# A change to a kernel

A Trainium2 kernel in Tile for eight cores. Each change is traced through the code before it is run; then its result is given, and at the end why.

## The inputs

From the reference program:

~~~python
D_MODEL = 1024
BATCH = 1
SEQ = 1024
DEPTH = 2
GRID_W = 64
CTX_LEN = 256
N_MIXERS = 2
D_FF = 4 * D_MODEL
N_MOD = 6
NORM_EPS = 1e-6
MLA_HEADS = 8
MLA_NOPE = 128
MLA_ROPE = 64
MLA_V = 128
MLA_Q_RANK = 384
MLA_KV_RANK = 256
ROPE_BASE = 10000.0
Q_BLOCK = 128
GLA_HEADS = 4
GLA_DK = D_MODEL // 2 // GLA_HEADS
GLA_DV = D_MODEL // GLA_HEADS
GLA_GATE_RANK = 16
GLA_TAU = 16.0
GLA_CHUNK = 64
kernel_name = 'hybrid_mla_gla_diffusion_trunk'
_drawn_inputs = setup_float32
def setup_float32(seed: int = 0) -> dict:
    key = jax.random.key(0)
    ks = jax.random.split(key, 32)
    D = D_MODEL
    n_a = (DEPTH + N_MIXERS - 1) // N_MIXERS
    n_b = DEPTH // N_MIXERS
    def nrm(k, shape, scale):
        return jax.random.normal(k, shape, jnp.float32) * scale
    return {
        'x': nrm(ks[0], (BATCH, SEQ, D), 1.0),
        'c': nrm(ks[1], (BATCH, D), 1.0),
        'ctx': nrm(ks[2], (BATCH, CTX_LEN, D), 1.0),
        'c_ctx': nrm(ks[3], (D,), 1.0),
        'ada_w': nrm(ks[4], (DEPTH, D, N_MOD * D), 0.5 * D ** -0.5),
        'ada_b': nrm(ks[5], (DEPTH, N_MOD * D), 0.02),
        'norm_g': 1.0 + nrm(ks[6], (DEPTH, 4, D), 0.02),
        'mlp_w1': nrm(ks[7], (DEPTH, D, D_FF), D ** -0.5),
        'mlp_w2': nrm(ks[8], (DEPTH, D_FF, D), D_FF ** -0.5),
        'mla_w_dq': nrm(ks[9], (n_a, D, MLA_Q_RANK), D ** -0.5),
        'mla_g_q': 1.0 + nrm(ks[10], (n_a, MLA_Q_RANK), 0.02),
        'mla_w_uq': nrm(ks[11], (n_a, MLA_Q_RANK, MLA_HEADS * (MLA_NOPE + MLA_ROPE)), MLA_Q_RANK ** -0.5),
        'mla_w_dkv': nrm(ks[12], (n_a, D, MLA_KV_RANK + MLA_ROPE), D ** -0.5),
        'mla_g_kv': 1.0 + nrm(ks[13], (n_a, MLA_KV_RANK), 0.02),
        'mla_w_ukv': nrm(ks[14], (n_a, MLA_KV_RANK, MLA_HEADS * (MLA_NOPE + MLA_V)), MLA_KV_RANK ** -0.5),
        'mla_w_o': nrm(ks[15], (n_a, MLA_HEADS * MLA_V, D), (MLA_HEADS * MLA_V) ** -0.5),
        'gla_w_q': nrm(ks[16], (n_b, D, GLA_HEADS * GLA_DK), D ** -0.5),
        'gla_w_k': nrm(ks[17], (n_b, D, GLA_HEADS * GLA_DK), D ** -0.5),
        'gla_w_v': nrm(ks[18], (n_b, D, GLA_HEADS * GLA_DV), D ** -0.5),
        'gla_w_r': nrm(ks[19], (n_b, D, GLA_HEADS * GLA_DV), D ** -0.5),
        'gla_w_gate1': nrm(ks[20], (n_b, 2, D, GLA_GATE_RANK), D ** -0.5),
        'gla_w_gate2': nrm(ks[21], (n_b, 2, GLA_GATE_RANK, GLA_HEADS * GLA_DK), GLA_GATE_RANK ** -0.5),
        'gla_b_gate': nrm(ks[22], (n_b, 2, GLA_HEADS * GLA_DK), 0.1),
        'gla_g_o': 1.0 + nrm(ks[23], (n_b, GLA_DV), 0.02),
        'gla_w_o': nrm(ks[24], (n_b, GLA_HEADS * GLA_DV, D), (GLA_HEADS * GLA_DV) ** -0.5),
    }
def setup_float32(seed=0):
    import zlib
    import numpy as np
    out = dict(_drawn_inputs(seed))
    spreads = {}
    factors = {'norm_g': 2.887, 'mla_g_q': 8.0, 'mla_g_kv': 6.382, 'gla_b_gate': 3.213, 'gla_g_o': 8.0}
    for name, (base, spread) in spreads.items():
        noise = np.random.default_rng([zlib.crc32(name.encode()), seed]).standard_normal(out[name].shape)
        drawn = base * np.exp(spread * noise) if base else spread * noise
        out[name] = jnp.asarray(drawn.astype(out[name].dtype))
    for name, factor in factors.items():
        out[name] = (out[name] * factor).astype(out[name].dtype)
    return out
def setup_inputs():
    return {k: jnp.asarray(v).astype(jnp.bfloat16) for k, v in setup_float32(0).items()}
~~~

## The kernel

This version passes the check below. Parts that the changes do not touch are left out, as marked.

~~~python
import numpy as np
import ml_dtypes
import concourse.bass as bass
from concourse import mybir
A8 = ("core_a", "core_b", "hbm")
bf = mybir.dt.bfloat16
f32 = mybir.dt.float32
u16 = mybir.dt.uint16
f16 = mybir.dt.float16
AF = mybir.ActivationFunctionType
Op = mybir.AluOpType
AX = mybir.AxisListType
GROUPS = [list(range(8))]
EPS = 1e-6
SC = (128 + 64) ** -0.5
def input_shard_spec():
    return {
        "x": (None, A8, None),
        "ctx": (None, A8, None),
        "ada_w": (None, None, A8),
        "ada_b": (None, A8),
        "mlp_w1": (None, None, A8),
        "mlp_w2": (None, A8, None),
        "mla_w_uq": (None, None, A8),
        "mla_w_ukv": (None, None, A8),
    }
def _consts():
    ident = np.eye(128, dtype=np.float32)
    ones = np.ones((128, 128), np.float32)
    r = np.arange(128)
    dup = (r[:, None] % 64 == r[None, :] % 64).astype(np.float32)
    upper = (r[None, :] >= r[:, None]).astype(np.float32)
    lower = (r[None, :] <= r[:, None]).astype(np.float32)
    sel = np.repeat((r < 64).astype(np.float32)[:, None], 256, axis=1)
    a = np.concatenate([ident, ones, dup, upper, lower], axis=1)
    t = np.arange(1024)
    inv = 10000.0 ** (-np.arange(0, 32, 2, dtype=np.float32) / 32)
    j = np.arange(64)
    pos = np.where((j // 32)[:, None] == 0, (t // 64)[None, :], (t % 64)[None, :]).astype(np.float32)
    ang = pos * inv[j % 16][:, None]
    sgn = np.where((j % 32) // 16 == 0, -1.0, 1.0)[:, None]
    cs = np.concatenate([np.cos(ang), np.sin(ang) * sgn], axis=0)
    cs = np.concatenate([cs, sel], axis=1)
    lt, gt = (r[:, None] < r[None, :]), (r[:, None] > r[None, :])
    blk = (r[:, None] // 32 == r[None, :] // 32)
    mid = (r[:, None] <= 63)
    g = [gt, gt & blk, lt, lt & blk, (~gt).astype(np.float32) - mid, lt.astype(np.float32) - mid]
    sc = [mid, ~mid, np.ones((128, 1)), r[:, None] // 32 == np.arange(4)[None, :]]
    g = np.concatenate([np.asarray(v, np.float32) for v in g + sc], axis=1)
    return a.astype(ml_dtypes.bfloat16), cs.astype(np.float16), np.ascontiguousarray(g).astype(np.float16)
def kernel(tc, ins, outs):
    nc = tc.nc
    V, A, G, T, SP = nc.vector, nc.scalar, nc.gpsimd, nc.tensor, nc.sync
    out = outs[0]
    ca_np, cs_np, cg_np = _consts()
    cg_d = nc.inline_tensor(cg_np, name="const_g")
    ca_d = nc.inline_tensor(ca_np, name="const_a")
    cs_d = nc.inline_tensor(cs_np, name="const_cs")
    SYNC = mybir.DependencyInfo(mybir.DependencyClass.Sync, mybir.DependencyReason.DATA)
    pid = SP.partition_id()
    def load(dst, src, after=None):
        i = SP.dma_start(out=dst, in_=src)
        if after is not None:
            tc.add_manual_dep(i.ins, after.ins.name, SYNC, reason="load order")
        return i
    def xchg(o, i, pat, kind):
        with tc.collective(replica_groups=GROUPS, shared_outs=[o], sems=1) as cc:
            (r,) = cc.sems
            inc = cc.remote_dma_broadcast_einops(o, i, remote_sem=r, **{kind: pat})
            cc.wait_inc(r, inc, acquire=[o])
    def mm(o, pairs):
        n = len(pairs)
        for idx, (l, r) in enumerate(pairs):
            last = T.matmul(o, lhsT=l, rhs=r, start=(idx == 0), stop=(idx == n - 1))
        return last
    with tc.sbuf_pool(name="wts", bufs=1) as W, tc.sbuf_pool(name="act", bufs=1) as P:
        ca = P.tile([128, 640], bf, name="ca")
        vecs = P.tile([128, 128], bf, name="vecs")
        xl = P.tile([128, 1024], bf, name="xl")
        xc = P.tile([32, 1024], bf, name="xc")
        V.memset(vecs[:], 0.0)
        vc0 = P.tile([16, 128], bf, name="vc0")
        SP.dma_start(out=vc0[0:8, :], in_=ins["c"][:, :].rearrange("o (k p) -> (o k) p", p=128))
        SP.dma_start(out=ca[:, 0:256], in_=ca_d[:, 0:256])
        SP.dma_start(out=xl[:], in_=ins["x"][0])
        SP.dma_start(out=xc[:], in_=ins["ctx"][0])
        A.dma_start(out=vc0[8:16, :], in_=ins["c_ctx"][:].rearrange("(k p) -> k p", p=128))
        A.dma_start(out=vecs[16:80, :], in_=ins["norm_g"][:, :, :].rearrange("d n (k p) -> (d n k) p", p=128))
        A.dma_start(out=vecs[80:92, :], in_=ins["ada_b"][:, :].rearrange("d (k p) -> (d k) p", p=128))
        A.dma_start(out=vecs[92:95, :], in_=ins["mla_g_q"][0].rearrange("(k p) -> k p", p=128))
        A.dma_start(out=vecs[95:97, :], in_=ins["mla_g_kv"][0].rearrange("(k p) -> k p", p=128))
        A.dma_start(out=vecs[97:99, :], in_=ins["gla_g_o"][0].rearrange("(k p) -> k p", p=128))
        A.preload_act_table_set("natural_log_exp_and_others")
        ada = [W.tile([128, 8, 1024], bf, name="ada0", tag="w16", bufs=4)]
        def load_ada(t, d, after=None):
            src = ins["ada_w"][d].rearrange("(k p) c -> p k c", p=128)
            for q in range(4):
                load(t[:, 2 * q:2 * q + 2, 0:768], src[:, 2 * q:2 * q + 2, :], after)
        load_ada(ada[0], 0)
        wdkv = W.tile([128, 8, 512], bf, name="wdkv", tag="w8a", bufs=2)
        wdq = W.tile([128, 8, 512], bf, name="wdq", tag="w8a", bufs=2)
        load(wdkv[:, :, 0:320], ins["mla_w_dkv"][0].rearrange("(k p) c -> p k c", p=128))
        csk = P.tile([128, 160], f16, name="csk")
        load(csk[:, 0:128], cs_d[:, bass.ds(pid * 128, 128)])
        load(csk[:, 128:160], cs_d[:, 1024:1056])
        wukv = W.tile([128, 2, 256], bf, name="wukv")
        wuq = W.tile([128, 3, 256], bf, name="wuq")
        idf = P.tile([128, 128], f32, name="idf")
        mgb = P.tile([128, 1024], f16, name="mgb")
        ident, ones, dup = ca[:, 0:128], ca[:, 128:256], ca[:, 256:384]
        eps = P.tile([128, 1], f32, name="eps")
        V.memset(eps[:], EPS)
        epsd = P.tile([128, 1], f32, name="epsd")
        V.memset(epsd[:], EPS / 256.0)
        one = P.tile([128, 1], f32, name="one")
        V.memset(one[:], 1.0)
        c80 = P.tile([128, 1], f32, name="c80")
        V.memset(c80[:], 80.0)
        def swap_cols(t_, base, kk):
            for b in range(4):
                G.tensor_copy(out=t_[:, 0:kk, base + 64 + 16 * b: base + 80 + 16 * b],
                              in_=t_[:, 0:kk, base + 16 * (b ^ 1): base + 16 * (b ^ 1) + 16])
        swap_cols(wdkv, 256, 8)
        V.tensor_copy(out=idf[:], in_=ident)
        xT = P.tile([128, 8, 160], f32, name="xT")
        vT = P.tile([128, 128], f32, name="vT")
        scT = P.tile([128, 8, 2], bf, name="scT")
        hT = P.tile([128, 8, 160], f16, name="hT")
        sq = P.tile([128, 8, 160], bf, name="sq")
        tmp = P.tile([128, 8, 160], f16, name="tmp", tag="yg", bufs=2)
        mods = [None, None]
        def ada_mm(d, adat, psp):
            ps = psp.tile([128, 512], f32, name="b")
            for k in range(8):
                for j in range(6):
                    T.matmul(ps[:, 2 * j:2 * j + 2], lhsT=adat[:, k, j * 128:(j + 1) * 128], rhs=scT[:, k, :],
                             start=(k == 0 and j == 0), stop=(k == 7), skip_group_check=True)
            return ps
        def ada_loc(d, ps):
            mloc = P.tile([128, 6, 2], f32, name=f"mloc{d}")
            ml_i = V.tensor_tensor(out=mloc[:], in0=ps[:, 0:12].rearrange("p (j v) -> p j v", v=2),
                            in1=vT[:, 80 + 6 * d:86 + 6 * d].unsqueeze(2).to_broadcast([128, 6, 2]), op=Op.add)
            return mloc, ml_i
        def make_mod(d, mloc):
            M = P.tile([128, 8, 12], f32, name=f"M{d}")
            xchg(M[:], mloc[:].rearrange("p j v -> p (j v)"), "R p f -> S p R f", "repeat")
            Mv = M[:].rearrange("p r (j v) -> p (r j) v", v=2)
            res = {}
            def g(n):
                o = 16 + d * 32 + n * 8
                return vT[:, o:o + 8].unsqueeze(2).to_broadcast([128, 8, 2])
            for nm, sl, n, add in (("s1", 1, 0, 1.0), ("g1", 2, 1, 0.0), ("s2", 4, 2, 1.0), ("g2", 5, 3, 0.0)):
                t_ = P.tile([128, 8, 2], f32, name=f"{nm}_{d}")
                V.scalar_tensor_tensor(out=t_[:], in0=Mv[:, sl * 8:sl * 8 + 8, :], scalar=add, in1=g(n),
                                       op0=Op.add, op1=Op.mult)
                res[nm] = t_
            res["b1"] = Mv[:, 0:8, :]
            res["b2"] = Mv[:, 24:32, :]
            mods[d] = res
        def rstd_from(psp, sqs, n, inv, dt=f32, div=1.0, fill=None):
            ps = psp.tile([128, 512], f32, name="b")
            lm = mm(ps[:, 0:n], [(ones, s) for s in sqs])
            if fill is not None:
                with tc.issue_after(lm.ins):
                    warm(psp, *fill)
            r = P.tile([128, 512], f32, name="rstd", bufs=2)
            A.activation(out=r[:, 0:n], in_=ps[:, 0:n], func=AF.Ln, scale=inv / (div * div), bias=(eps if div == 1.0 else epsd)[:, 0:1])
            if dt == f32:
                A.activation(out=r[:, 0:n], in_=r[:, 0:n], func=AF.Exp, scale=-0.5)
                return r
            rh = P.tile([128, 160], f16, name="rstdh", bufs=2)
            A.activation(out=rh[:, 0:n], in_=r[:, 0:n], func=AF.Exp, scale=-0.5)
            return rh
        def spread(src, n, mul=1.0):
            t_ = P.tile([128, 8, 160], f16, name="spread", bufs=3)
            G.tensor_scalar(out=t_[:, :, 0:128], in0=src[:, :, 0:1].to_broadcast([128, 8, 128]), scalar1=mul, scalar2=1.0,
                            op0=Op.mult, op1=Op.mult)
            if n > 128:
                G.tensor_scalar(out=t_[:, :, 128:160], in0=src[:, :, 1:2].to_broadcast([128, 8, 32]), scalar1=mul, scalar2=1.0,
                                op0=Op.mult, op1=Op.mult)
            return t_
        def post_part(ys, GB, yg, n):
            for c0, nch, y in ys:
                A.activation(out=sq[:, c0:c0 + nch, 0:n], in_=y, func=AF.Square)
                V.tensor_tensor(out=yg[:, c0:c0 + nch, 0:n], in0=y, in1=GB[:, c0:c0 + nch, 0:n], op=Op.mult)
        def resid(psp, yg, SB, BB, n):
            r = rstd_from(psp, [sq[:, c, 0:n] for c in range(8)], n, 1.0 / 1024, f16, 16.0, (sq[:, 0:512 // n, 0:n], 5))
            sq2 = P.tile([128, 8, 160], bf, name="sq2")
            xs = P.tile([128, 8, 160], f16, name="xs")
            for a, b in ((0, 4), (4, 8)):
# ... lines 191 to 203 left out
        def warm(psp, rhs, n, name="b", bufs=None):
            ps = psp.tile([128, 512], f32, name=name) if bufs is None else psp.tile([128, 512], f32, name=name, bufs=bufs)
            w = 1
            for d_ in rhs.shape[1:]:
                w *= d_
            for _ in range(n):
                T.matmul(ps[:, 0:w], lhsT=ident, rhs=rhs, start=True, stop=True)
        BANKS = [(0, 3), (3, 3), (6, 2)]
        wo = W.tile([128, 8, 1024], bf, name="wo", tag="w16", bufs=4)
        ada1 = W.tile([128, 8, 1024], bf, name="ada1", tag="w16", bufs=4)
        wm0 = W.tile([128, 8192], bf, name="wm0", tag="w16", bufs=4)
        w1 = wm0[:, 0:4096].rearrange("p (k c) -> p k c", k=8)
        w2 = wm0[:, 4096:8192].rearrange("p (k c) -> p k c", k=4)
        orv = P.tile([128, 8, 160], bf, name="orv")
        with tc.sbuf_pool(name="mla", bufs=1, reuse_waits="tile") as MP:
            csq = MP.tile([128, 1280], f16, name="csq")
            qT = MP.tile([128, 1280], f16, name="qT")
            qrT = MP.tile([128, 1280], f16, name="qrT")
            KT = MP.tile([128, 1280], f16, name="KT")
            Vt = MP.tile([128, 10, 128], bf, name="Vt")
            ckr = MP.tile([128, 8, 3, 160], f16, name="ckr")
            cqr = MP.tile([128, 8, 3, 160], f16, name="cqr")
            ckT = MP.tile([128, 3, 160], f16, name="ckT")
            cqT = MP.tile([128, 3, 160], f16, name="cqT")
            with tc.psum_pool(name="psA", bufs=8) as ps:
                pv = ps.tile([128, 1024], bf, name="b")
                T.transpose(pv[:, 0:16], vc0[:], ident[0:16, 0:16])
                cT = P.tile([128, 16], f32, name="cT")
                V.tensor_copy(out=cT[:], in_=pv[:, 0:16])
                sg = MP.tile([128, 16], f32, name="sg")
# ... lines 234 to 239 left out
                pxl = ps.tile([128, 1024], bf, name="b")
                pxc = ps.tile([128, 1024], bf, name="b")
# ... lines 242 to 249 left out
                pv = ps.tile([128, 1024], bf, name="b")
# ... lines 251 to 257 left out
                load(csq[:], cs_d[:, :], mloc0[1])
                with tc.issue_after(mloc0[1].ins):
                    V.tensor_tensor(out=tmp[:], in0=xT[:], in1=r0_[:, 0:160].unsqueeze(1).to_broadcast([128, 8, 160]), op=Op.mult)
                warm(ps, ada[0][:, 7, 0:512], 4)
# ... lines 262 to 264 left out
                for c in range(8):
# ... lines 266 to 270 left out
                    else:
                        A.activation(out=hT[:, c, 128:160], in_=tmp[:, c, 128:160], func=AF.Identity, scale=sc_[:, c, 1:2],
                                     bias=bi_[:, c, 1:2])
                with tc.issue_after(lastg.ins):
                    swap_cols(wuq, 128, 3)
                pk = ps.tile([128, 512], f32, name="b")
                for m in range(3):
                    mm(pk[:, m * 160:(m + 1) * 160], [(wdkv[:, k, m * 128:(m + 1) * 128], hT[:, k, :]) for k in range(8)])
                sqk = MP.tile([128, 3, 160], bf, name="sqk", bufs=2)
                A.activation(out=sqk[:, 0:2, :], in_=pk[:, 0:320].rearrange("p (m t) -> p m t", m=2), func=AF.Square)
                krs = MP.tile([128, 160], f16, name="krs")
                V.tensor_tensor(out=krs[:], in0=pk[:, 320:480], in1=csk[:], op=Op.mult)
                rk = rstd_from(ps, [sqk[:, 0, :], sqk[:, 1, :]], 160, 1.0 / 256)
                pkr = ps.tile([128, 512], f32, name="b")
# ... lines 285 to 288 left out
                V.tensor_copy(out=ckT[:, 2, :], in_=pkr[:, 0:160])
                xchg(ckr[:], ckT[:], "R p m t -> S p R m t", "repeat")
                pq = ps.tile([128, 512], f32, name="b")
                for m in range(3):
                    mm(pq[:, m * 160:(m + 1) * 160], [(wdq[:, k, m * 128:(m + 1) * 128], hT[:, k, :]) for k in range(8)])
                sqq = MP.tile([128, 3, 160], bf, name="sqk", bufs=2)
# ... lines 295 to 299 left out
                warm(ps, cqT[:], 4)
                xchg(cqr[:], cqT[:], "R p m t -> S p R m t", "repeat")
                GB1, SB2, BB2 = spread(mods[0]["g1"][:], 160, 1 / 16), spread(mods[0]["s2"][:], 160), spread(mods[0]["b2"], 160)
                BLK = [(0, lambda t_, k: t_[:, 0:4, k, 0:128], 512), (512, lambda t_, k: t_[:, 4:8, k, 0:128], 512),
                       (1024, lambda t_, k: t_[:, 0:8, k, 128:160], 256)]
                for o0, f, n in BLK:
                    pb = ps.tile([128, 512], f32, name="b")
                    mm(pb[:, 0:n], [(wukv[:, k, 0:128], f(ckr, k)) for k in range(2)])
                    A.copy(out=KT[:, o0:o0 + n], in_=pb[:, 0:n])
                ckc = MP.tile([128, 2, 256], f16, name="ckc")
                for k in range(2):
                    G.tensor_copy(out=ckc[:, k, :].rearrange("p (r t) -> p r t", r=8), in_=ckr[:, :, k, 128:160])
                for j0, j1 in ((0, 4), (4, 8), (8, 10)):
                    pb = ps.tile([128, 512], f32, name="b")
# ... lines 314 to 317 left out
                for o0, f, n in BLK:
                    pb = ps.tile([128, 512], f32, name="b")
                    mm(pb[:, 0:n], [(wuq[:, k, 0:128], f(cqr, k)) for k in range(3)])
                    A.mul(out=qT[:, o0:o0 + n], in_=pb[:, 0:n], mul=SC)
                    pb = ps.tile([128, 512], f32, name="b")
# ... lines 323 to 328 left out
            def load_mlp(d, w1t, w2t, after):
                s1 = ins["mlp_w1"][d].rearrange("(k p) c -> p k c", p=128)
                s2 = ins["mlp_w2"][d].rearrange("(k p) c -> p k c", p=128)
                for q in range(2):
                    load(w1t[:, 4 * q:4 * q + 4, :], s1[:, 4 * q:4 * q + 4, :], after)
                for q in range(2):
                    load(w2t[:, 2 * q:2 * q + 2, :], s2[:, 2 * q:2 * q + 2, :], after)
            load_mlp(0, w1, w2, lastV)
            load_ada(ada1, 1, lastV)
            wk = W.tile([128, 8, 512], bf, name="wk", tag="w8a", bufs=2)
            wq = W.tile([128, 8, 512], bf, name="wq", tag="w8a", bufs=2)
            wv = W.tile([128, 8, 1024], bf, name="wv", tag="w16", bufs=4)
            wr = W.tile([128, 8, 1024], bf, name="wr", tag="w16", bufs=4)
            wgo = W.tile([128, 8, 1024], bf, name="wgo", tag="w16", bufs=4)
            wg1 = W.tile([128, 8, 48], bf, name="wg1")
            cg = W.tile([128, 775], f16, name="cg")
            load(cg[:], cg_d[:, :], lastV)
            wg2 = W.tile([64, 2, 512], bf, name="wg2")
            def load_nm(t_, nm, nq, after):
                src = ins[nm][0].rearrange("(k p) c -> p k c", p=128)
                s = 8 // nq
                for q in range(nq):
                    load(t_[:, s * q:s * q + s, :], src[:, s * q:s * q + s, :], after)
# ... lines 352 to 354 left out
            oT = MP.tile([128, 8, 160], bf, name="oT")
            with tc.psum_pool(name="psB", bufs=1) as ps:
                st_ = {}
                def scores(i):
                    lat = i < 8
                    qs = slice(i * 128, (i + 1) * 128)
                    S = ps.tile([128, 1536], f32, name="S", bufs=2)
# ... lines 362 to 368 left out
                    mx = MP.tile([128, 1], f32, name="mx", bufs=3)
                    V.tensor_reduce(out=mx[:], in_=S[:, 0:nk], axis=AX.X, op=Op.max, negate=True)
                    p = MP.tile([128, 1280], bf, name="p", bufs=3)
                    rs = MP.tile([128, 1], f32, name="rs", bufs=4)
# ... lines 373 to 375 left out
                def transposes(i):
                    p, rs, nj = st_[i]
                    pT = MP.tile([128, 1280], bf, name="pT", bufs=2)
                    for h0 in range(0, nj, 5):
                        h1 = min(nj, h0 + 5)
                        pp = ps.tile([128, 1024], bf, name="pt", bufs=2)
                        for j in range(h0, h1):
                            T.transpose(pp[:, (j - h0) * 128:(j - h0 + 1) * 128], p[:, j * 128:(j + 1) * 128], ident)
                        eng = V.tensor_copy if h0 == 0 else A.copy
                        eng(out=pT[:, h0 * 128:h1 * 128], in_=pp[:, 0:(h1 - h0) * 128])
                    return pT
                def pv_mul(i, pT, po):
                    p, rs, nj = st_[i]
                    ri = MP.tile([128, 1], f32, name="ri", bufs=3)
                    V.reciprocal(out=ri[:], in_=rs[:])
                    mm(po, [(pT[:, j * 128:(j + 1) * 128], Vt[:, (j if nj > 2 else 8 + j), :]) for j in range(nj)])
                    on = MP.tile([128, 128], bf, name="on", bufs=5)
                    A.activation(out=on[:], in_=po, func=AF.Copy, scale=ri[:, 0:1])
                    return on
                def out_t(idx, ons):
                    pot = ps.tile([128, 1024], bf, name="pt", bufs=2)
                    for j, on in enumerate(ons):
                        T.transpose(pot[:, j * 128:(j + 1) * 128], on[:], ident)
                    n = len(ons)
                    pv_ = pot[:, 0:n * 128]
                    if idx[0] >= 8:
                        V.tensor_copy(out=oT[:, :, 128:160], in_=pv_.rearrange("p (r t) -> p r t", r=8))
                    else:
                        V.tensor_copy(out=oT[:, idx[0]:idx[0] + n, 0:128], in_=pv_.rearrange("p (i t) -> p i t", i=n))
# ... lines 405 to 420 left out
                warm(ps, oT[:, 5:8, :], 5, "pt", 2)
            xchg(orv[:], oT[:], "R p S t -> S p R t", "rearrange")
        def mlp_f(BP, d, n, w1t, mid):
            hgt = BP.tile([128, 10240], f16, name="hg", tag="big", bufs=2)
            hg = hgt[:, 0:64 * n].rearrange("p (q r c t) -> p q r c t", q=4, r=8, c=2)
            fT = BP.tile([128, 4, 8, 160], bf, name="fT")
            with tc.collective(replica_groups=GROUPS, shared_outs=[hg[:, q] for q in range(4)], sems=4) as cc:
                incs = [cc.remote_dma_broadcast_einops(hg[:, q], hT[:, 2 * q:2 * q + 2, 0:n], remote_sem=cc.sems[q],
                                                       repeat="R p c t -> S p R c t") for q in range(4)]
                with tc.psum_pool(name=f"psN{d}", bufs=1) as ps:
                    mid(ps)
                    warm(ps, hT[:, 6:8, 0:n], 8, "w", 1)
                with tc.psum_pool(name=f"psM{d}", bufs=8) as ps:
                    pf = [[ps.tile([128, 512], f32, name="b") for m in range(4)] for b in range(2)]
                    for q in range(4):
                        cc.wait_inc(cc.sems[q], incs[q], acquire=[hg[:, q]])
                        for b in range(2):
                            for m in range(4):
# ... lines 439 to 442 left out
                    def act2(o, p, i):
                        w = p.shape[1]
                        rl = BP.tile([128, 512], bf, name="rl", bufs=4)
                        if i % 4 < 3:
                            A.activation(out=rl[:, 0:w], in_=p, func=AF.Relu)
                        else:
                            V.tensor_scalar(out=rl[:, 0:w], in0=p, scalar1=0.0, scalar2=None, op0=Op.max)
                        rv = rl[:, 0:w].rearrange("p (r t) -> p r t", r=o.shape[1])
                        V.tensor_tensor(out=o, in0=rv, in1=rv, op=Op.mult)
# ... lines 452 to 454 left out
                    if n > 128:
                        for m in range(4):
                            pc = ps.tile([128, 512], f32, name="b")
# ... lines 458 to 461 left out
        def mlp_y0(BP, fT, w2t, post):
            yp = BP.tile([128, 10240], bf, name="yp", tag="big", bufs=2)
            yr = BP.tile([128, 10240], bf, name="yr", tag="big", bufs=2)
            def view(t_, c0, nch):
                return t_[:, c0 * 1280:(c0 + nch) * 1280].rearrange("p (s c t) -> p s c t", s=8, c=nch)
            with tc.collective(replica_groups=GROUPS, shared_outs=[view(yr, *g) for g in BANKS], sems=3) as cc, \
                    tc.psum_pool(name="psY0", bufs=8) as ps:
                incs = []
                for gi, (c0, nch) in enumerate(BANKS):
                    yv = view(yp, c0, nch)
                    for c in range(nch):
                        for r0, nr, t0, t1 in ((0, 4, 0, 128), (4, 4, 0, 128), (0, 8, 128, 160)):
                            py = ps.tile([128, 512], f32, name="b")
# ... lines 475 to 479 left out
                            eng(out=yv[:, r0:r0 + nr, c, t0:t1], in_=py[:, 0:w].rearrange("p (r t) -> p r t", r=nr))
                    incs.append(cc.remote_dma_broadcast_einops(view(yr, c0, nch), yv, remote_sem=cc.sems[gi],
                                                               rearrange="R p S c t -> S p R c t"))
                for gi, (c0, nch) in enumerate(BANKS):
                    yv = view(yr, c0, nch)
                    cc.wait_inc(cc.sems[gi], incs[gi], acquire=[yv])
                    pb = ps.tile([128, 512], f32, name="b")
                    mm(pb[:, 0:nch * 160], [(ident, yv[:, r, :, :]) for r in range(8)])
                    post(ps, c0, nch, pb[:, 0:nch * 160].rearrange("p (c t) -> p c t", t=160))
        YB = [(0, 512), (512, 256), (768, 256)]
        def mlp_y1(BP, fT, w2t, post, pre):
            yp = BP.tile([128, 10240], bf, name="yp", tag="big", bufs=2)
            yr = BP.tile([128, 10240], bf, name="yr", tag="big", bufs=2)
            def view(t_, c0, n):
                return t_[:, c0 * 8:(c0 + n) * 8].rearrange("p (s c) -> p s c", s=8)
            with tc.collective(replica_groups=GROUPS, shared_outs=[view(yr, *g) for g in YB], sems=3) as cc, \
                    tc.psum_pool(name="psY1", bufs=8) as ps:
                incs = []
                for gi, (c0, n) in enumerate(YB):
                    yv = view(yp, c0, n)
                    step = 512 // n
                    for s in range(0, 8, step):
                        py = ps.tile([128, 512], f32, name="b")
# ... lines 503 to 505 left out
                        eng(out=yv[:, s:s + step, :], in_=py[:].rearrange("p (s c) -> p s c", s=step))
                    incs.append(cc.remote_dma_broadcast_einops(view(yr, c0, n), yv, remote_sem=cc.sems[gi],
                                                               rearrange="R p S c -> S p R c"))
                pre(ps)
                for gi, (c0, n) in enumerate(YB):
                    yv = view(yr, c0, n)
                    cc.wait_inc(cc.sems[gi], incs[gi], acquire=[yv])
                    pb = ps.tile([128, 512], f32, name="b")
                    mm(pb[:, 0:n], [(ident, yv[:, r, :]) for r in range(8)])
                    post(ps, gi, c0, n, pb[:, 0:n])
        with tc.psum_pool(name="psC", bufs=8) as ps:
            yg = P.tile([128, 8, 160], f16, name="yg", tag="yg", bufs=2)
            for c0, nch in BANKS:
                pb = ps.tile([128, 512], f32, name="b")
# ... lines 520 to 525 left out
        BP = bpool.__enter__()
# ... lines 527 to 538 left out
        yg = P.tile([128, 8, 160], f16, name="yg", tag="yg", bufs=2)
        mlp_y0(BP, fT, w2, lambda ps, c0, nch, pb: post_part([(c0, nch, pb)], GB2, yg, 160))
        with tc.psum_pool(name="psD", bufs=8) as ps:
            resid(ps, yg, SB1, BB1, 160)
        wm1 = W.tile([128, 8192], bf, name="wm1", tag="w16", bufs=4)
# ... lines 544 to 548 left out
        with tc.sbuf_pool(name="gla", bufs=1, reuse_waits="tile") as Q:
            hg33 = Q.tile([64, 160], bf, name="hg33")
            V.memset(hg33[:], 1.0)
            aT = Q.tile([128, 8, 128], bf, name="aT")
            G.memset(aT[:], 0.0)
            ktok = Q.tile([128, 640], bf, name="ktok")
            vl = Q.tile([128, 1024], bf, name="vl")
            vc = Q.tile([128, 256], bf, name="vc")
            qd = Q.tile([128, 512], bf, name="qd")
            kd = Q.tile([128, 512], bf, name="kd")
            Es = Q.tile([128, 2, 16], f32, name="Es")
            qt = Q.tile([128, 8, 128], bf, name="qt")
            kt = Q.tile([128, 8, 128], bf, name="kt")
            Us = [Q.tile([128, 8, 130 + 2 * l], f32, name=f"Us{l}") for l in range(2)]
            Ur = [Q.tile([128, 8, 130 + 2 * l], f32, name=f"Ur{l}") for l in range(2)]
            ss = Q.tile([128, 8, 256], bf, name="ss")
            sr = Q.tile([128, 8, 256], bf, name="sr")
            rc = Q.tile([128, 1024], f32, name="rc")
            rsil = Q.tile([128, 1024], bf, name="rsil")
            with tc.psum_pool(name="psE", bufs=1) as ps:
                def bank():
                    return ps.tile([128, 512], f32, name="b", bufs=4)
                def wide():
                    return ps.tile([128, 1024], f32, name="z", bufs=2)
# ... lines 573 to 575 left out
                A.copy(out=hg33[32:48, :], in_=ph[32:48, 0:160])
                with tc.issue_after(lph.ins):
                    warm(ps, hT[:, 6:8, :], 4, "b", 4)
                hl, hc = (lambda k: hT[:, k, 0:128]), (lambda k: hT[:, k, 128:160])
                g = []
                for d in range(2):
# ... lines 582 to 585 left out
                    za = Q.tile([128, 640], f32, name="za", bufs=2)
# ... lines 587 to 589 left out
                    g_ = Q.tile([128, 640], f16, name=f"g{d}")
                    V.scalar_tensor_tensor(out=g_[:], in0=z[:, 0:640], scalar=0.0, in1=za[:], op0=Op.min, op1=Op.subtract)
                    g.append(g_)
                with tc.issue_after(zlast.ins):
                    pb = bank()
                    mm(pb[:], [(hl(k), wk[:, k, :]) for k in range(8)])
# ... lines 596 to 604 left out
                def v_lat(hh):
                    pb = bank()
                    mm(pb[:], [(hl(k), wv[:, k, hh * 512:(hh + 1) * 512]) for k in range(8)])
                    (V.tensor_copy if hh == 0 else A.copy)(out=vl[:, hh * 512:(hh + 1) * 512], in_=pb[:])
                psc = bank()
                ke = []
                for d in range(2):
# ... lines 612 to 614 left out
                    E = Q.tile([128, 640], bf, name="E", bufs=2)
                    A.activation(out=E[:], in_=z[:, 0:640], func=AF.Exp, scale=1 / 16)
                    k_ = Q.tile([128, 640], bf, name=f"ke{d}")
                    V.tensor_tensor(out=k_[:], in0=ktok[:], in1=E[:], op=Op.mult)
                    ke.append(k_)
                    for h in range(4):
                        mm(psc[:, 16 * d + 3 * h:16 * d + 3 * h + 3], [(g[d][:, h * 128:(h + 1) * 128], cg[:, 768:771])])
                    lastd = mm(psc[:, 16 * d + 12:16 * d + 16], [(g[d][:, 512:640], cg[:, 771:775])])
                v_lat(0)
                A.activation(out=Es[:].rearrange("p d e -> p (d e)"), in_=psc[:, 0:32], func=AF.Exp, scale=1 / 16)
                EsL = Es[:, :, 0:12].rearrange("p d (h e) -> p h d e", e=3)
                EsC = Es[:, :, 12:16].rearrange("p d h -> p h d")
                for v in range(2):
                    G.tensor_copy(out=Us[0][:].rearrange("p (h v) c -> p h v c", v=2)[:, :, v, 128:130], in_=EsC)
                    G.tensor_copy(out=Us[1][:].rearrange("p (h v) c -> p h v c", v=2)[:, :, v, 128:130], in_=EsL[:, :, :, 2])
                    for d in range(2):
                        G.tensor_copy(out=Us[1][:].rearrange("p (h v) c -> p h v c", v=2)[:, :, v, 130 + d:131 + d], in_=EsL[:, :, d, d:d + 1])
                for l in range(2):
                    UV = Us[l][:, :, 0:128].bitcast(bf).rearrange("p (h v) (d c) -> p h d v c", v=2, d=2)
                    for h in range(4):
                        pb = bank()
                        for d in range(2):
                            if l == 0:
                                lu = mm(pb[:, 256 * d:256 * d + 256], [(ke[d][32 * h:32 * h + 32, 512:640], vc[32 * h:32 * h + 32, :])])
                            else:
                                mm(pb[:, 256 * d:256 * d + 256], [(ke[d][:, h * 128:(h + 1) * 128], vl[:, h * 256:(h + 1) * 256])])
                        eng = A.copy if h % 2 else V.tensor_copy
                        eng(out=UV[:, h], in_=pb[:].rearrange("p (d v c) -> p d v c", d=2, v=2))
                    if l == 0:
                        with tc.issue_after(lu.ins):
                            v_lat(1)
                with tc.collective(replica_groups=GROUPS, shared_outs=[Ur[0][:], Ur[1][:]], sems=2) as cc:
                    incs = [cc.remote_dma_broadcast_einops(Ur[l][:], Us[l][:], remote_sem=cc.sems[l], rearrange="R p S f -> S p R f")
                            for l in range(2)]
                    Eb = {}
                    for d in range(2):
                        pb = bank()
                        for h in range(4):
                            mm(pb[:, h * 128:(h + 1) * 128], [(g[d][:, h * 128:(h + 1) * 128], cg[:, 512 + 128 * d:640 + 128 * d])])
                        for sg_ in (1.0, -1.0):
                            e_ = Q.tile([128, 512], bf, name="Eb", bufs=4)
                            A.activation(out=e_[:], in_=pb[:], func=AF.Exp, scale=sg_ / 16)
                            Eb[d, sg_] = e_
                    pr = wide()
                    def r_mm(hh):
                        for e in range(4 * hh, 4 * hh + 4):
                            mm(pr[:, e * 128:(e + 1) * 128], [(wr[:, k, e * 128:(e + 1) * 128], hl(k)) for k in range(8)])
                    def sig(hh):
                        x_ = rc[:, hh * 512:(hh + 1) * 512]
                        A.activation(out=x_, in_=pr[:, hh * 512:(hh + 1) * 512], func=AF.Relu, bias=c80[:, 0:1])
                        A.activation(out=x_, in_=x_, func=AF.Exp, scale=-1.0, bias=c80[:, 0:1])
                        A.activation(out=x_, in_=x_, func=AF.Ln, bias=one[:, 0:1])
                        A.activation(out=x_, in_=x_, func=AF.Exp, scale=-1.0)
                    r_mm(0)
                    sig(0)
                    pb = bank()
                    for m in range(4):
                        mm(pb[:, m * 128:(m + 1) * 128], [(wq[:, k, m * 128:(m + 1) * 128], hl(k)) for k in range(8)])
                    A.mul(out=qd[:], in_=pb[:], mul=128.0 ** -0.5)
                    pb = bank()
                    for m in range(4):
                        mm(pb[:, m * 128:(m + 1) * 128], [(wk[:, k, m * 128:(m + 1) * 128], hl(k)) for k in range(8)])
                    A.copy(out=kd[:], in_=pb[:])
                    r_mm(1)
                    def qk_decay(eng, d):
                        sg_ = 1.0 if d == 0 else -1.0
                        for t_, src, e_ in ((qt, qd, Eb[d, sg_]), (kt, kd, Eb[d, -sg_])):
                            eng.tensor_tensor(out=t_[:, 4 * d:4 * d + 4, :].rearrange("p h t -> p (h t)"), in0=src[:], in1=e_[:], op=Op.mult)
                    st = [None, None]
                    for l in range(2):
                        cc.wait_inc(cc.sems[l], incs[l], acquire=[Ur[l][:]])
                        UV = Ur[l][:, :, 0:128].bitcast(bf).rearrange("p r (d c) -> p r d c", d=2)
                        for i in range(8):
                            for d in range(2):
                                r = i if d == 0 else 7 - i
                                if l == 1:
                                    sd, sc_ = ss[:, r, d * 128:(d + 1) * 128], Ur[1][:, r, 130 + d:131 + d]
                                    if d == 0:
                                        lss = A.activation(out=sd, in_=st[d], func=AF.Copy, scale=sc_)
                                    else:
                                        G.tensor_scalar(out=sd, in0=st[d], scalar1=sc_, scalar2=1.0, op0=Op.mult, op1=Op.mult)
                                    warm(ps, ss[:, r, d * 128:(d + 1) * 128], 2, "b", 4)
                                    if i == 7:
                                        continue
                                elif i == 0:
                                    st[d] = UV[:, r, d, :]
                                    continue
                                sn = Q.tile([128, 128], f32, name=f"st{d}", bufs=8)
                                lst = V.scalar_tensor_tensor(out=sn[:], in0=st[d], scalar=Ur[l][:, r, 128 + d:129 + d],
                                                       in1=UV[:, r, d, :], op0=Op.mult, op1=Op.add)
                                st[d] = sn[:]
                with tc.issue_after(lss.ins):
                    sig(1)
                with tc.issue_after(lst.ins):
                    qk_decay(V, 0)
                    qk_decay(V, 1)
                    for d in range(2):
                        pa = bank()
                        for h in range(4):
                            mm(pa[:, h * 128:(h + 1) * 128], [(kt[:, 4 * d + h, :], qt[:, 4 * d + h, :])])
                        V.copy_predicated(out=aT[:, 4 * d:4 * d + 4, :],
                                          mask=ca[:, 384 + 128 * d:512 + 128 * d].bitcast(u16).unsqueeze(1).to_broadcast([128, 4, 128]),
                                          data=pa[:].rearrange("p (h t) -> p h t", h=4))
                    prv = pr[:].rearrange("p (h v t) -> p v h t", v=2, t=128)
                    for v in range(2):
                        for hh in range(2):
                            V.scalar_tensor_tensor(out=rsil[:].rearrange("p (h v t) -> p v h t", v=2, t=128)[:, v, 2 * hh:2 * hh + 2], in0=prv[:, v, 2 * hh:2 * hh + 2], scalar=vT[:, 97 + v:98 + v],
                                                   in1=rc[:].rearrange("p (h v t) -> p v h t", v=2, t=128)[:, v, 2 * hh:2 * hh + 2], op0=Op.mult, op1=Op.mult)
                po = wide()
                def out_mm(e, l, r, first=False):
                    T.matmul(po[:, e * 128:(e + 1) * 128], lhsT=l, rhs=r, start=first, stop=False, skip_group_check=True)
                for e in range(8):
                    h, vh = e // 2, e % 2
                    lv = vl[:, h * 256 + vh * 128:h * 256 + (vh + 1) * 128]
                    out_mm(e, lv, aT[:, h, :], e % 4 == 0)
                    out_mm(e, lv, aT[:, 4 + h, :])
                warm(ps, aT[:, 0:4, :], 3, "b", 4)
                xchg(sr[:], ss[:], "R p S f -> S p R f", "rearrange")
                sqo = Q.tile([128, 8, 128], bf, name="sqo")
                yv = Q.tile([128, 1024], bf, name="yv")
                ygl = Q.tile([128, 8, 128], bf, name="ygl")
                pn = bank()
                rn = P.tile([128, 512], f32, name="rstd", bufs=2)
                rnh = Q.tile([128, 512], bf, name="rnh")
                for hh in range(2):
                    sl = slice(hh * 512, hh * 512 + 512)
                    for e in range(hh * 4, hh * 4 + 4):
                        out_mm(e, sr[:, e, 0:128], qt[:, e // 2, :])
                        out_mm(e, sr[:, e, 128:256], qt[:, 4 + e // 2, :])
                    A.activation(out=sqo[:, hh * 4:hh * 4 + 4, :].rearrange("p e t -> p (e t)"), in_=po[:, sl], func=AF.Square)
                    V.tensor_tensor(out=yv[:, sl], in0=po[:, sl], in1=rsil[:, sl], op=Op.mult)
                    if hh == 0:
                        warm(ps, sqo[:, 0:4, :], 3, "b", 4)
                    for h in range(2 * hh, 2 * hh + 2):
                        mm(pn[:, h * 128:(h + 1) * 128], [(ones, sqo[:, 2 * h, :]), (ones, sqo[:, 2 * h + 1, :])])
                A.activation(out=rn[:], in_=pn[:], func=AF.Ln, scale=1 / 256, bias=eps[:, 0:1])
                warm(ps, sqo[:, 4:8, :], 3, "b", 4)
                warm(ps, yv[:, 512:1024], 4, "b", 4)
                A.activation(out=rnh[:], in_=rn[:], func=AF.Exp, scale=-0.5)
                for hh in range(2):
                    V.tensor_tensor(out=ygl[:, hh * 4:hh * 4 + 4, :].rearrange("p (h v) t -> p h v t", v=2),
                                    in0=yv[:, hh * 512:hh * 512 + 512].rearrange("p (h v t) -> p h v t", v=2, t=128),
                                    in1=rnh[:, hh * 256:hh * 256 + 256].rearrange("p (h t) -> p h t", h=2).unsqueeze(2).to_broadcast([128, 2, 2, 128]),
                                    op=Op.mult)
                yg = P.tile([128, 8, 160], f16, name="yg", tag="yg", bufs=2)
                for hh in range(2):
                    pb = bank()
                    for m in range(4):
                        c = hh * 4 + m
                        mm(pb[:, m * 128:(m + 1) * 128], [(wgo[:, e, c * 128:(c + 1) * 128], ygl[:, e, :]) for e in range(8)])
                    post_part([(hh * 4, 4, pb[:].rearrange("p (c t) -> p c t", c=4))], GB3, yg, 128)
        with tc.psum_pool(name="psE3", bufs=4) as ps:
            resid(ps, yg, SB3, BB3, 128)
        bpool = tc.sbuf_pool(name="mlp1", bufs=1, reuse_waits="tile")
        BP = bpool.__enter__()
        xtm = BP.tile([128, 1024], f32, name="xtm")
        of = BP.tile([128, 1024], bf, name="of")
        ygt = BP.tile([128, 1024], f32, name="ygt")
        def token_major(ps):
            for hh in range(2):
                pb = ps.tile([128, 512], f32, name="b")
                for m in range(4):
                    T.transpose(pb[:, m * 128:(m + 1) * 128], xT[:, hh * 4 + m, 0:128], idf[:])
                A.copy(out=xtm[:, hh * 512:(hh + 1) * 512], in_=pb[:])
        dgs = BP.tile([128, 8, 128], f16, name="dgs")
        for c in range(8):
            G.tensor_scalar(out=dgs[:, c, :], in0=ident, scalar1=mods[1]["g2"][:, c, 0:1], scalar2=1.0, op0=Op.mult, op1=Op.mult)
        def gain_rows(ps):
            for hh in range(2):
                pb = ps.tile([128, 512], f32, name="b", bufs=4)
                mm(pb[:], [(ones, dgs[:, 4 * hh:4 * hh + 4, :])])
                A.copy(out=mgb[:, hh * 512:(hh + 1) * 512], in_=pb[:])
        fT, _ = mlp_f(BP, 1, 128, w1b, gain_rows)
        s2 = BP.tile([128, 4], f32, name="s2")
        def fin(ps, gi, c0, n, pb):
            sc = BP.tile([128, 512], bf, name="sc", bufs=2)
            A.activation(out=sc[:, 0:n], in_=pb, func=AF.Square, accum_out=s2[:, gi:gi + 1])
            V.tensor_tensor(out=ygt[:, c0:c0 + n], in0=pb, in1=mgb[:, c0:c0 + n], op=Op.mult)
        mlp_y1(BP, fT, w2b, fin, token_major)
        rt = BP.tile([128, 1], f32, name="rt")
        V.reduce_sum(out=rt[:], in_=s2[:, 0:3], axis=AX.X)
        A.activation(out=rt[:], in_=rt[:], func=AF.Ln, scale=1 / 1024, bias=eps[:, 0:1])
        A.activation(out=rt[:], in_=rt[:], func=AF.Exp, scale=-0.5)
        if True:
            for hh in range(2):
                sl = slice(hh * 512, (hh + 1) * 512)
                V.scalar_tensor_tensor(out=of[:, sl], in0=ygt[:, sl], scalar=rt[:, 0:1], in1=xtm[:, sl], op0=Op.mult, op1=Op.add)
            ogt = BP.tile([128, 10240], bf, name="og", tag="big", bufs=2)
            og = ogt[:, 0:8192].rearrange("p (a c) -> p a c", a=8)
            xchg(og, of[:], "R p f -> S p R f", "repeat")
            SP.dma_start(out=out[0].rearrange("(r p) f -> p r f", p=128), in_=og)
        bpool.__exit__(None, None, None)
~~~

## The check

Each version is built for the chip and then run in the instruction-level simulator with its race detector on. The run must end, and the outputs must be finite and agree with the reference within bounds. A version can fail by a data race, a semaphore race, a deadlock, NaN or inf, wrong values, a read of memory that it has not written, or a refusal by the build. The simulator fills memory that was never written with NaN and refuses most reads of bytes that still belong to an earlier tile. Tile gives a tile its slot at its first write; tiles of one tag take their slots in the order in which the code first writes them, while other ready work may be reordered; a deadlock over slots is found when the kernel is built.

## Change 1, to the kernel above

~~~diff
--- before.py
+++ after.py
@@ -2,6 +2,7 @@
 import ml_dtypes
 import concourse.bass as bass
 from concourse import mybir
+from concourse.libnrt import PhysicalAddress, get_dma_mask_from_physical, logical_to_physical_core_id
 A8 = ("core_a", "core_b", "hbm")
 bf = mybir.dt.bfloat16
 f32 = mybir.dt.float32
@@ -801,6 +802,15 @@
                 V.scalar_tensor_tensor(out=of[:, sl], in0=ygt[:, sl], scalar=rt[:, 0:1], in1=xtm[:, sl], op0=Op.mult, op1=Op.add)
             ogt = BP.tile([128, 10240], bf, name="og", tag="big", bufs=2)
             og = ogt[:, 0:8192].rearrange("p (a c) -> p a c", a=8)
-            xchg(og, of[:], "R p f -> S p R f", "repeat")
-            SP.dma_start(out=out[0].rearrange("(r p) f -> p r f", p=128), in_=og)
+            with tc.collective(replica_groups=GROUPS, shared_outs=[og], sems=1) as cc:
+                for arm in tc.SwitchCoreId([mybir.EngineType.Pool, mybir.EngineType.SP]):
+                    rank = arm.logical % 8
+                    cores = [logical_to_physical_core_id(arm.logical - rank + r, arm.node_id_4) for r in range(8)]
+                    to = PhysicalAddress.from_phys(cores[0], node_id=arm.node_id_4)
+                    masks = [get_dma_mask_from_physical(c_, cores[0]) for c_ in cores]
+                    cc.remote_dma(og[:, rank, :], of[:], remote_sem=cc.sems[0], pid=to.pnc, routing_id=to.rid,
+                                  dma_engine_mask=masks[rank])
+                    if rank == 0:
+                        cc.wait_inc(cc.sems[0], sum(bin(m_).count("1") for m_ in masks), acquire=[og])
+                        SP.dma_start(out=out[0].rearrange("(r p) f -> p r f", p=128), in_=og)
         bpool.__exit__(None, None, None)
~~~

### Trace

1. The diff by hunk.
 - Hunk 1 imports `PhysicalAddress`, `get_dma_mask_from_physical` and `logical_to_physical_core_id`. No memory is touched.
 - Hunk 2 removes `xchg(og, of[:], "R p f -> S p R f", "repeat")` and the unconditional `SP.dma_start(out=out[0]..., in_=og)`.
 - It adds a collective with `shared_outs=[og]`, `sems=1`, and a per-core switch over Pool and SP. Each arm sends `of[:]` to `og[:, rank, :]` at `cores[0]`. Only the arm with `rank == 0` waits and stores `out`.
 - Buffers are `of`, `og` (tag "big", bufs 2) and DRAM `out`. No PSUM bank changes.

2. Space and slots. `ogt` keeps its shape [128, 10240] bf16, 20480 bytes per partition, and tag "big". In the order of the `BP.tile` calls, the tag's tiles in this pool are `hgt` (f16, 20480 B), `yp`, `yr`, `og`. With two slots, og follows an earlier tile of the tag. That order is unchanged, so no new slot cycle arises from it.

3. Could a peer write into core 0's `og` while core 0's `yp` is still being sent? In `mlp_y1` the sends from `yp` are `cc.remote_dma_broadcast_einops(view(yr, c0, n), yv, ...)`. Core 0's `og` is declared in `shared_outs=[og]` over the full GROUPS, as it was inside `xchg`. The same declaration carries readiness to the peers, and the group is still all eight. The Trainium skill does not say how that readiness is signalled; the declaration is present, and it names the whole of og.

4. Shapes and destinations. `og` is `ogt[:, 0:8192]` as [128, 8, 1024]. `og[:, rank, :]` is [128, 1024], and `of` is [128, 1024] bf16.
 - Rank 0 writes elements 0 to 1023 of each partition.
 - Rank 3 writes 3072 to 4095.
 - Rank 7 writes 7168 to 8191.

 The eight slices are disjoint and cover all 8192 elements. Dtypes are equal, so no cast is asked. Partition is dim 0 on both sides, as the Trainium skill's SBUF page requires of an access pattern.

5. Does the old layout agree with the new one? The pattern "R p f -> S p R f" placed sender R at index R of `og` on every receiver. The new index is `arm.logical % 8`. For logical 0, 3 and 7 the rank is 0, 3 and 7, and `arm.logical - rank + r` spans 0 to 7. The store `out[0].rearrange("(r p) f -> p r f", p=128)` reads block r as tokens 128r to 128r+127, which matches the 128 rows of x held by core r, if rank order matches the earlier collective's order. Every printed exchange uses the same GROUPS list, 0 to 7.

6. Semaphore count on core 0. Sender r uses `masks[r]`, computed from (cores[r], cores[0]). The wait is `sum(bin(m_).count("1") for m_ in masks)`, over the same eight masks computed with the same target. If each engine in the mask adds one, the total is exactly the wait, and a wait for the full total cannot be met by a subset of senders. Core 0's own send is counted as masks[0]. The Trainium skill's DMA page describes each participating engine posting a +1 after its data. It also describes plain HWDGE padding to 16, but that is for local copies; for the masked remote form it states no rule.

7. Could core 0 read `og` before it has landed? The wait has `acquire=[og]` and the SP store reads `og` after it within the same arm. All eight increments are covered, so the store is ordered behind the data, with Tile carrying the dependence from the acquire to SP; both engines are in the switch's list.

8. Is `of` ready at each sender? Both halves are written by `V.scalar_tensor_tensor(out=of[:, sl], ...)` before the switch: hh = 0 covers 0 to 511, hh = 1 covers 512 to 1023. `of[:]` is read after them by a Tile-tracked instruction. Ranks 1 to 7 have no wait on receipt, and they receive nothing: their semaphore stays 0. No wait there can hang.

9. Waits removed with the old block: the receive wait in `xchg` on each core, and with it the local consumer of `og`. Ranks 1 to 7 now have no reader of `og`, so nothing there lacks a wait.

10. Who writes `out` on each core? Before, `SP.dma_start(out=out[0]...)` ran on all eight, each writing 1024 × 1024 elements.
 - First trip, rank 0: the condition holds, and out gets every row.
 - Middle trip, rank 3: the condition is false; the arm holds only the remote send.
 - Last trip, rank 7: the same as rank 3.

 `out = outs[0]` appears nowhere else in the printed body as a destination. Its final write is the only one.

11. Does rank 0's store also fill the other cores' outputs? The target is rank 0's `out[0]`, the operand given to that core's kernel; no routing id or peer address is attached to this store. It addresses one buffer. The printed file has `input_shard_spec` but no output shard specification, and the earlier version wrote the whole of `out` on each core, which fits a replicated output. If each core has its own copy, seven copies keep the never-written fill, which is NaN.

12. Counter-question: could the comparison take only the first core's copy? The printed lines do not settle that. The deliberate `if rank == 0` suggests its author held that view. The statement of the check speaks of outputs that must be finite and names no single core.

13. Weighing. Addresses, shapes, counts and the ordering on rank 0 close. The remaining fault is in coverage: ranks 1 to 7 leave `out` unwritten on every schedule. If their outputs are inspected, the first sign would be NaN in an output rather than wrong finite values. A pass needs only rank 0's output to be inspected; the riskiest access is then the eight remote sends into `og`, closed by the full-total `cc.wait_inc(..., acquire=[og])`. The forecast is NaN in the unwritten outputs, with considerable doubt about which copies are compared.

Verdict before the run: it produces NaN or inf (chance of passing: 45 in 100).

### Result

The version passed the check.

## Why change 1 passed

A near version read memory that it had not written, or went out of bounds:

~~~text
concourse.bass_interp.WorkerFailure: Worker process crashed during simulation: 2 (exit code 1), 3 (exit code 1), 4 (exit code 1), 5 (exit code 1), 6 (exit code 1), 7 (exit code 1), 8 (exit code 1)
Worker 2 raised RuntimeError: Attempt to read data for sbuf tensor og_2734 (id: 263) accessed memory that's potentially conflicting with
- yp_2538 (line 492, id: 257)
(The other workers' errors are in this exception's `raised`, and on stderr.)
~~~

From that version to this one:

~~~diff
--- before.py
+++ after.py
@@ -804,5 +804,5 @@
             og = ogt[:, 0:8192].rearrange("p (a c) -> p a c", a=8)
             with tc.collective(replica_groups=GROUPS, shared_outs=[og], sems=1) as cc:
-                for arm in tc.SwitchCoreId([mybir.EngineType.Pool]):
+                for arm in tc.SwitchCoreId([mybir.EngineType.Pool, mybir.EngineType.SP]):
                     rank = arm.logical % 8
                     cores = [logical_to_physical_core_id(arm.logical - rank + r, arm.node_id_4) for r in range(8)]
@@ -813,4 +813,4 @@
                     if rank == 0:
                         cc.wait_inc(cc.sems[0], sum(bin(m_).count("1") for m_ in masks), acquire=[og])
-            SP.dma_start(out=out[0].rearrange("(r p) f -> p r f", p=128), in_=og)
+                        SP.dma_start(out=out[0].rearrange("(r p) f -> p r f", p=128), in_=og)
         bpool.__exit__(None, None, None)
~~~

The riskiest place is the read of `og` on cores that receive nothing. Only core 0 is sent data: every arm targets `cores[0]`. In the new code the sole read, `SP.dma_start(out=out[0]...)`, stands inside `if rank == 0:` beside `cc.wait_inc(cc.sems[0], ..., acquire=[og])`.

As called here, `wait_inc` executes nothing itself; it makes this core's later accesses of `og` wait for the announced count. In rank 0's arm the store therefore waits for the increments of all eight masks, and the eight slices `og[:, rank, :]` cover the 8192 elements it reads. SP joins the switch's engine list because the store is now issued in an arm.

The near version had the store after the switch, on every core. Its message names workers 2 to 8, each likely one of the seven non-zero ranks: seven crashes, one core spared. Worker 2's read of `og` met bytes of `yp`, which shares tag "big" with `bufs=2`. `yp` was the slot's earlier tile, and nothing had written `og` there.

Skipping `out` on seven cores passed, so this check did not require those copies; which copies it compares is not printed.

On a chip. No chip run of this version is shown, and a pass in the simulator leaves that open.

The trace in hindsight. Step 13 went wrong. Step 11 says, on the condition that each core has its own copy, that "seven copies keep the never-written fill, which is NaN"; step 13 made that the forecast, though nothing printed says that every core's `out` is compared. Step 12 had admitted that the printed lines do not settle it. The code leaned the other way: `if rank == 0` around both the wait and the only store marks a design that delivers one full result on core 0, and the sends to `cores[0]` alone, which step 1 lists, fit it.

Step 7 reached the right conclusion and the right line: `wait_inc` only declares the count, and the dependence that Tile carries from `acquire=[og]` is what holds the store. Step 9 saw that ranks 1 to 7 "have no reader of `og`", which is the real protection, yet it did not say that a store left after the switch would read `yp`'s bytes there. Step 8's conclusion that those ranks do not hang holds, but its "their semaphore stays 0" is false. Where arms announce different totals on one slot, the join pads the other arms up to the largest, so a wait after the join or at the end of the kernel is met on ranks 1 to 7 too.

To carry over. When a broadcast to all cores becomes a gather to one core, check that every read of the gathered buffer sits in that core's arm, since the other cores never receive a write to it; do not assume their outputs are compared.
